# A change to a kernel

A Trainium2 kernel in raw Bass. Each change is traced through the code before it is run; then its result is given, and at the end why.

## The inputs

From the reference program:

~~~python
D_MODEL = 2048
BATCH = 1
SEQ = 256
DEPTH = 1
DEC_BATCH = 8
DEC_SEQ = 1
PAST_LEN = 2048
PAGE_SIZE = 128
S5_WIDTH = D_MODEL // 2
S5_GROUP = 16
S5_GROUPS = S5_WIDTH // S5_GROUP
S5_STATE = 64
HG_WIDTH = D_MODEL // 2
HG_HEAD_DIM = 128
HG_HEADS = HG_WIDTH // HG_HEAD_DIM
HG_CHUNK = 64
SPLIT_SIZES = (S5_WIDTH, HG_WIDTH, HG_WIDTH, HG_WIDTH, HG_WIDTH, D_MODEL, D_MODEL)
IN_COLS = sum(SPLIT_SIZES)
SPLIT_POINTS = tuple(np.cumsum(SPLIT_SIZES)[:-1].tolist())
N_GROUPS = 4
EXPERTS_PER_GROUP = 8
N_EXPERTS = N_GROUPS * EXPERTS_PER_GROUP
TOP_K = 2
D_EXPERT = 256
PLE_DIM = 256
DEEPNORM_ALPHA = (2 * DEPTH) ** 0.25
DEEPNORM_BETA = (8 * DEPTH) ** -0.25
LN_EPS = 1e-5
RMS_EPS = 1e-6
DT_MIN = 1e-3
DT_MAX = 1e-1
kernel_name = "s5_hgrn2_gated_parallel_hiermoe_decoder_step"
F32 = jnp.float32
~~~

The reference program's inputs, by name, type and shape:

~~~text
x_prompt: float32 [1, 256, 2048]
x_sample: float32 [8, 1, 2048]
p_prompt: float32 [1, 1, 256, 256]
p_sample: float32 [1, 8, 1, 256]
state_s5_re: float32 [1, 8, 64, 64]
state_s5_im: float32 [1, 8, 64, 64]
state_hgrn: float32 [1, 8, 8, 128, 128]
w_in: float32 [1, 2048, 9216]
s5_lambda_re: float32 [1, 64, 64]
s5_lambda_im: float32 [1, 64, 64]
s5_log_dt: float32 [1, 64]
s5_b_re: float32 [1, 64, 64, 16]
s5_b_im: float32 [1, 64, 64, 16]
s5_c_re: float32 [1, 64, 16, 64]
s5_c_im: float32 [1, 64, 16, 64]
s5_d: float32 [1, 1024]
s5_w_glu: float32 [1, 1024, 1024]
hg_lower_bounds: float32 [1, 1024]
hg_norm_gain: float32 [1, 128]
w_branch_a: float32 [1, 1024, 2048]
w_branch_b: float32 [1, 1024, 2048]
w_out: float32 [1, 2048, 2048]
ln1_gain: float32 [1, 2048]
ln1_bias: float32 [1, 2048]
w_group_router: float32 [1, 2048, 4]
b_group_router: float32 [1, 4]
w_expert_router: float32 [1, 2048, 32]
b_expert_router: float32 [1, 32]
w_exp_gate: float32 [1, 32, 2048, 256]
w_exp_up: float32 [1, 32, 2048, 256]
w_exp_down: float32 [1, 32, 256, 2048]
w_ple_proj: float32 [1, 256, 2048]
w_ple_gate: float32 [1, 2048, 2048]
ln2_gain: float32 [1, 2048]
ln2_bias: float32 [1, 2048]
~~~

## The kernel

This version passes the check below. Parts that the changes do not touch are left out, as marked.

~~~python
from contextlib import ExitStack
import numpy as np
import concourse.bass as bass
from concourse import mybir
F32 = mybir.dt.float32
F32R = mybir.dt.float32r
I32 = mybir.dt.int32
U32 = mybir.dt.uint32
ALU = mybir.AluOpType
ACT = mybir.ActivationFunctionType
AX_X = mybir.AxisListType.X
P = 128
D = 2048
KD = D // P
# ... lines 15 to 19 left out
KW = W // P
# ... lines 21 to 31 left out
PLANS = [[[0, 1, 2, 3], [4, 5, 6, 7]] + QUADS[:2] + PAIRS[4:6] + QUADS[2:]] + [PAIRS] * 4
# ... lines 33 to 42 left out
C_ID, C_LT, C_IO, C_MJ, C_MC, C_MB, C_CS = 0, 128, 256, 384, 388, 390, 392
# ... lines 44 to 46 left out
def shape_constants():
    r = np.arange(128)
    c = np.zeros((128, C_END), np.float32)
    c[:, C_ID:C_ID + 128] = np.eye(128)
# ... lines 51 to 64 left out
RD = 4
RH = 2
# ... lines 67 to 73 left out
def build(nc, t, outs):
    base = (nc.sbuf_base + 63) // 64 * 64
    end = nc.sbuf_usable_end
    R_CONST = base
    R_XT = R_CONST + 17920
# ... lines 79 to 81 left out
    R_RAW = R_GAB + 2 * KD * NT * 4
    R_HI = R_RAW + RD * 8192
    R_AR = R_HI + RH * 8192
    assert R_AR + 59520 <= end
    used_const = [R_CONST]
    def at(name, off, shape, dt=F32):
        return nc.alloc_sbuf_tensor_at(name, shape, dt, offset=off)
    def const(name, shape, dt=F32):
# ... lines 90 to 92 left out
        off = used_const[0]
        used_const[0] = off + (size + 31) // 32 * 32
        assert used_const[0] <= R_XT, name
        return at(name, off, shape, dt)
    ident = const("ident", [P, 128])
# ... lines 98 to 103 left out
    rowsel_at = used_const[0]
    rowsel = const("rowsel", [HG, HG, 128])
    masks_at = used_const[0]
    masks = const("masks", [P, 8, 128])
    dskip = const("dskip", [P, KW])
    gnorm = const("gnorm", [P, 1])
    lbraw = const("lbraw", [P, KW])
    lb = const("lb", [P, KW])
    oml = const("oml", [P, KW])
    sigtmp_at = used_const[0]
# ... lines 114 to 119 stand in the diff
    stats = const("stats", [P, 3, 4, 6])
    mv = const("mv", [P, 3, 2])
    rstd = const("rstd", [P, 3])
    nmr = const("nmr", [P, 3])
    XT = at("XT", R_XT, [P, KD, NT])
    U = at("U", R_Z, [P, KW, NT])
    Q = at("Q", R_Z + ZSZ, [P, KW, NT])
# ... lines 127 to 133 left out
    raw = at("raw", R_RAW, [P, RD, 2048])
    lo = at("lo", R_RAW, [P, RD, 2048], F32R)
    hi = at("hi", R_HI, [P, RH, 2048], F32R)
# ... lines 137 to 196 left out
    plebuf = at("plebuf", sigtmp_at, [P, 4, NT])
# ... lines 198 to 205 left out
    outh = at("outh", R_AR + 16384, [P, 2, 512], F32R)
    outl = at("outl", R_AR + 20480, [P, 2, 512], F32R)
    Xg = at("Xg", R_Z + 24576, [P, KD, 256])
    mslot = [at(f"mslot{n}", off, [P, 2048]) for n, off in enumerate(
        [R_GAB + 8192 * q for q in range(4)] + [R_RAW + 8192 * q for q in range(4)] + [R_HI, R_HI + 8192])]
    gsil = at("gsil", masks_at, [P, FE])
    hid = at("hid", masks_at + 1024, [P, FE])
# ... lines 213 to 219 stand in the diff
    lnrow = at("lnrow", R_AR + 45568, [KD, 2, 128])
    wsum = at("wsum", R_AR + 46720, [P, 2, 36])
    wall = at("wall", R_AR + 47264, [P, 2, 36])
    diag = at("diag", sigtmp_at, [P, 2, NT])
    spread_ln = at("spread_ln", R_AR + 16384, [P, 2, NT])
    small_at = [rowsel_at]
# ... lines 226 to 268 left out
    with ExitStack() as ctx:
# ... lines 270 to 272 left out
        s_const, s_id, s_vec = sem("const_loaded"), sem("identity_loaded"), sem("vectors_loaded")
        s_x = [sem("x_left_loaded"), sem("x_right_loaded")]
        s_par, s_bc = sem("s5_params_loaded"), sem("s5_bc_loaded")
        ln_ld, p_ld, r_ld, ln2_ld = sem("ln1_loaded"), sem("p_loaded"), sem("router_loaded"), sem("ln2_loaded")
        landed = [sem(f"chunk_landed{s}") for s in range(RD)]
        m_land = [sem(f"expert_chunk_landed{n}") for n in range(RM)]
        hi_done, lo_done, chunk_used = sem("high_done"), sem("low_done"), sem("chunk_used")
# ... lines 280 to 282 left out
        misc_ready = sem("side_bank_ready")
# ... lines 284 to 296 left out
        outT, st_out = sem("states_transposed"), sem("stores_done")
# ... lines 298 to 315 left out
        ple_sum, ple_sig = sem("ple_gate_summed"), sem("ple_sigmoid_done")
# ... lines 317 to 324 left out
        def chunk(n):
            def view(w, kq, cb, nk, nc_):
                return w[0, kq * nk * 128:(kq + 1) * nk * 128, cb * nc_:(cb + 1) * nc_].rearrange(
# ... lines 328 to 336 left out
            return view(t["w_out"], (n - N_O) % 4, (n - N_O) // 4, 4, 512)
        def ahead_of(n):
            return (n + 1,) if n + 1 < N_END else ()
        s5_at = {}
        for tau in range(NST):
            c = 12 + 2 * tau if tau < 10 else 32 + (tau - 10) * 4 // 5
# ... lines 343 to 352 stand in the diff
        first_block = [sum(len(b) for b in BLOCKS[:rnd]) for rnd in range(len(BLOCKS))]
        def block_of(rnd, g):
            for blk, groups in enumerate(BLOCKS[rnd]):
                if g in groups:
                    return blk, groups.index(g), g == groups[-1]
        def next_block(rnd, g):
# ... lines 359 to 361 left out
        def ple_places(cb, kqs):
            for kq in kqs:
                m_at["pg", cb, kq] = len(m_size)
# ... lines 365 to 375 left out
        for rnd, plan in enumerate(PLANS):
            for g, experts in enumerate(plan):
                for s in range(4):
# ... lines 379 to 381 left out
                    if rnd == 0 and g in PLE_AT:
                        ple_places(PLE_AT[g], PLE_SLICE.get(s, ()))
                if g:
                    down_places(rnd, g - 1)
            down_places(rnd, len(plan) - 1)
# ... lines 387 to 399 left out
        def side_read(eng, name):
            n, b, use = misc[name]
# ... lines 402 to 413 left out
        def _(pe):
            ring = [4, 5, 6, 7]
            def side(name):
# ... lines 417 to 419 left out
                misc[name] = (len(misc), b, uses[b])
# ... lines 421 to 425 left out
            def mm(out, w, x, start, stop):
                return nc.tensor.matmul(out, w, x, start=start, stop=stop)
            def mm3(out, wh, wl, xh, xl, start, stop):
                mm(out, wh, xh, start, False)
                mm(out, wh, xl, False, False)
                return mm(out, wl, xh, False, stop)
            pe.wait_ge(s_id, 16)
            for k in range(KD):
                if k % (KD // 2) == 0:
                    pe.wait_ge(s_x[k // (KD // 2)], 48)
                b = side(("x", k))
                for tt, (t0, tn) in enumerate(TOK):
# ... lines 438 to 445 stand in the diff
                        cols = slice(k * 512 + m * 128, k * 512 + (m + 1) * 128)
                        first, stop = kq == 0 and k == 0, last_kq and k == nk - 1
                        kx = kq * nk + k
                        if xh is None:
                            ins = mm(bank[m][:, 0:NT], raw[:, slot, cols], xraw[:, kx], first, stop)
                        else:
                            ins = mm3(bank[m][:, 0:NT], hi[:, hslot, cols], lo[:, slot, cols],
                                      xh[:, kx], xl[:, kx], first, stop)
                    if last_kq and m < 3:
                        ins.then_inc(acc_ready, 1)
                ins.then_inc(chunk_used, 1)
# ... lines 457 to 481 left out
            def hgrn(hg, p):
                H0 = hg * HG
                if p == 0:
                    for c in range(2):
                        b = side(("v", hg, c))
                        for hh in range(HG):
                            last = nc.tensor.transpose(b[:, hh * 128:(hh + 1) * 128],
                                                       IV[:, H0 + hh, c * 128:(c + 1) * 128], ident[:, :])
                        last.then_inc(misc_ready, 1)
                    pe.wait_ge(h_k, hg + 1)
                    for name, src, h0 in (("sv", IV, H0), ("sk", kk, 0)):
                        b = side((name, hg))
                        for hh in range(HG):
                            last = nc.tensor.transpose(b[0:NB, hh * 128:(hh + 1) * 128],
                                                       src[:, h0 + hh, T:NT], ident[:, :])
# ... lines 497 to 513 left out
                if p == 8:
                    pe.wait_ge(h_kts, hg + 1)
                    for c in range(2):
                        b = side(("k", hg, c))
                        for hh in range(HG):
                            last = nc.tensor.transpose(b[:, hh * 128:(hh + 1) * 128],
                                                       kt[:, 0, hh, c * 128:(c + 1) * 128], ident[:, :])
# ... lines 521 to 565 left out
            for c in range(N_GLU):
                if c == 1:
                    pe.wait_ge(dt_wide, 1)
                    b = side("par")
                    for i in range(3):
                        last = nc.tensor.transpose(b[:, 32 * i:32 * i + 32], parnat[:, i, :],
                                                   ident[0:32, 0:32])
                    last.then_inc(misc_ready, 1)
                if c == 5 or c == 6:
                    pe.wait_ge(blk_ready, c - 4)
                    for ri in range(2):
                        for half in range(2):
                            b = side((c, ri, half))
                            for q in range(4):
                                k = half * 4 + q
                                last = nc.tensor.transpose(
                                    b[:, q * 128:(q + 1) * 128],
                                    yblk[:, ri].rearrange("p t c -> p (t c)")[:, k * 128:(k + 1) * 128],
                                    ident[:, :])
                            last.then_inc(misc_ready, 1)
                if c == 7:
                    b = side("s")
                    for q in range(4):
                        last = nc.tensor.transpose(b[:, q * 128:(q + 1) * 128], snat[:, q // 2, q % 2, :],
                                                   ident[:, :])
# ... lines 591 to 610 left out
                for tau in s5_at.get(c, []):
# ... lines 612 to 614 left out
                if c == S5_END:
# ... lines 616 to 618 left out
                    b = side("fin")
                    for ri in range(2):
                        last = nc.tensor.transpose(b[0:NST, ri * 128:(ri + 1) * 128], fin[:, ri, :],
                                                   ident[:, :])
                    last.then_inc(misc_ready, 1)
                    b = side("xso")
                    for q in range(4):
# ... lines 626 to 633 stand in the diff
                    pe.wait_ge(lo_done, split_count(c) + 1)
# ... lines 635 to 641 stand in the diff
                    if n - n0 < parts[1]:
                        pe.wait_ge(a_lo, parts[0] + kq)
                    pe.wait_ge(lo_done, split_count(n) + 1)
                    dense_chunk(n, blk, 4, kq, kq == kqs - 1, xh, xl, None, n % RD, split_count(n) % RH)
                    if after is not None and kq == 1 and blk > blk0:
                        after(blk - blk0 - 1)
                if after is not None:
# ... lines 649 to 658 left out
            for k in range(2):
                for tt, (t0, tn) in enumerate(TOK):
                    last = nc.tensor.transpose(b2[k][:, t0:t0 + tn], ptok[0:tn, tt, k * 128:(k + 1) * 128],
                                               ident[0:tn, 0:tn])
# ... lines 663 to 665 left out
            for i in range(2):
                last = nc.tensor.transpose(b[:, i * KD:(i + 1) * KD], lnrow[:, i, :], ident[0:KD, 0:KD])
            last.then_inc(misc_ready, 1)
            def raw_logits(j):
# ... lines 670 to 674 left out
                for J in range(4 * j, 4 * j + 4):
                    last = mm(bank[7][0:36, 0:NT], wrr[:, J], XT[:, J], J == 0, J == KD - 1)
                if j == 3:
                    last.then_inc(logT_done, 1)
            def to_tokens(name, src, ready):
                def go(j):
                    pe.wait_ge(ready, j + 1)
                    for tt, (t0, tn) in enumerate(TOK):
                        b = side((name, j, tt))
                        for q in range(4):
                            last = nc.tensor.transpose(b[0:tn, q * 128:(q + 1) * 128],
                                                       src[:, 4 * j + q, t0:t0 + tn], ident[:, :])
# ... lines 687 to 689 left out
            dense(N_O, N_END, BLK_O, 4, MH, ML, to_tokens("h", XT, hpre), parts=(6, 4))
            def logits_by_token():
                b = side("log")
                pe.wait_ge(logT_read, 1)
                for tt, (t0, tn) in enumerate(TOK):
                    last = nc.tensor.transpose(b[0:tn, tt * 36:(tt + 1) * 36], logT[:, t0:t0 + tn],
                                               ident[0:36, 0:36])
# ... lines 697 to 731 left out
            def ple_gate(cb, kq):
                c = m_at["pg", cb, kq]
                m_landed(pe, c)
                if cb == 0 and kq == 0:
                    pe.wait_ge(ht_done, KD)
                for m in range(4):
                    if kq == 0:
                        banks_free(m)
                    for k in range(4):
                        last = mm(bank[m][:, 0:NT], mslot[c % RM][:, k * 512 + m * 128:k * 512 + (m + 1) * 128],
                                  HT[:, 4 * kq + k], kq == 0 and k == 0, kq == 3 and k == 3)
                    if kq == 3 and m < 3:
# ... lines 744 to 757 left out
            def ple_tokens(cb):
                pe.wait_ge(ple_mul, 4 * cb + 4)
                for tt, (t0, tn) in enumerate(TOK):
                    b = side(("ple", cb, tt))
                    for q in range(4):
                        last = nc.tensor.transpose(b[0:tn, q * 128:(q + 1) * 128], plebuf[:, q, t0:t0 + tn],
                                                   ident[:, :])
# ... lines 765 to 771 left out
            def rest(j):
                for tt, (t0, tn) in enumerate(TOK):
                    b = side(("rest", j, tt))
                    for q in range(4):
                        last = nc.tensor.transpose(b[0:tn, q * 128:(q + 1) * 128], HT[:, 4 * j + q, t0:t0 + tn],
                                                   ident[:, :])
                    last.then_inc(misc_ready, 1)
            def slots(rnd, g):
# ... lines 780 to 785 left out
                for tt, (t0, tn) in enumerate(TOK):
                    last = nc.tensor.transpose(b[:, t0:t0 + tn], sel[tt], ident[0:tn, 0:tn])
# ... lines 788 to 836 left out
            def gate_up(rnd, g, between):
# ... lines 838 to 847 left out
                for s in range(4):
                    slot = [m_at["g", rnd, g, s, i] for i in range(ne)]
# ... lines 850 to 854 left out
                    for i in range(ne):
                        m_landed(pe, slot[i])
                    for k in range(4):
                        kx = 4 * s + k
                        for i in range(ne):
                            rows = slice(width * i, width * (i + 1))
                            x = place_in_block * 128 + width * i
                            w = mslot[slot[i] % RM].rearrange("p (i k f) -> p k i f", k=4, i=2)
# ... lines 863 to 867 left out
            def down(rnd, g, after=None):
# ... lines 869 to 871 left out
                for h, (n0, n1) in enumerate(pieces(rnd, g)):
                    if after is not None and h:
                        for nb in range(*pieces(rnd, g)[h - 1]):
                            after(nb)
                    slot = [m_at["d", rnd, g, h, i] for i in range(ne)]
                    for i in range(ne):
                        m_landed(pe, slot[i])
                    for nb in range(n0, n1):
                        banks_free(nb)
                        for j in range(2):
                            for i in range(ne):
                                rows = slice(width * i, width * (i + 1))
                                at_ = (j * (n1 - n0) + nb - n0) * 512
                                last = mm(bank[nb][rows, :], hidT[:, j, rows],
                                          mslot[slot[i] % RM][:, at_:at_ + 512], j == 0, j == 1)
                                if nb == n1 - 1 and j == 1:
                                    last.then_inc(m_used, 1)
                if after is not None:
# ... lines 890 to 892 left out
            def turn(rnd, g):
                b = side(("hid", rnd, g))
                pe.wait_ge(hid_done, first_group[rnd] + g + 1)
                for j in range(2):
                    last = nc.tensor.transpose(b[:, j * 128:(j + 1) * 128], hid[:, j * 128:(j + 1) * 128],
                                               ident[:, :])
                last.then_inc(misc_ready, 1)
            def expert_round(rnd):
# ... lines 901 to 906 left out
                for g in range(groups):
                    nxt = next_block(rnd, g)
                    def between(s):
# ... lines 910 to 916 left out
                        if nxt is not None:
# ... lines 918 to 925 left out
                        if rnd == 0 and g in PLE_AT:
                            for kq in PLE_SLICE.get(s, ()):
                                ple_gate(PLE_AT[g], kq)
# ... lines 929 to 934 left out
                        ple_tokens(PLE_AT[g])
                    turn(rnd, g)
                for nb in range(4):
                    scatter(rnd, groups - 2, nb)
                down(rnd, groups - 1, lambda nb: scatter(rnd, groups - 1, nb))
            def norm_rows(again):
# ... lines 941 to 948 stand in the diff
            with pe.If(more > 0):
                for rnd in range(1, len(PLANS)):
                    expert_round(rnd)
                norm_rows(1)
        @block.sync
# ... lines 954 to 959 stand in the diff
                    sp.dma_start(craw[:, i], t[n][0].rearrange("(k g) c n -> (g c) k n", g=8)).then_inc(s_bc, 16)
# ... lines 961 to 971 stand in the diff
                sp.dma_start(rowsel[:, :, :], cc[0:HG, C_RS:C_RS + 512].rearrange("p (h n) -> p h n", h=HG)).then_inc(
# ... lines 973 to 995 stand in the diff
                sp.dma_start(raw[:, n % RD, :].rearrange("p (k n) -> p k n", k=c.shape[1]), c).then_inc(
                    landed[n % RD], 16)
            def slot_free(c):
                if c >= RM:
                    sp.wait_ge(m_used, c - RM + 1)
                elif c < 4:
                    sp.wait_ge(a_lo, 9)
                elif c < 8:
                    sp.wait_ge(chunk_used, N_END - RD + c - 4 + 1)
                else:
                    sp.wait_ge(chunk_used, N_END - RH + c - 8 + 1)
            def ple_load(cb, kqs):
                for kq in kqs:
                    c = m_at["pg", cb, kq]
                    slot_free(c)
                    sp.dma_start(mslot[c % RM].rearrange("p (k n) -> p k n", k=4),
                                 t["w_ple_gate"][0].rearrange("(k p) n -> p k n", p=P)[
                                     :, 4 * kq:4 * kq + 4, cb * 512:(cb + 1) * 512]).then_inc(m_land[c % RM], 16)
# ... lines 1014 to 1019 left out
            def expert_round(rnd):
                plan = PLANS[rnd]
                number = {}
                def expert(g, i):
                    e = plan[g][i]
                    return bass.ds(e if e < FIXED else number[g][i], 1)
                def gate_up_load(g, s):
                    for i in range(len(plan[g])):
# ... lines 1028 to 1034 left out
                def down_load(g):
                    for h, (n0, n1) in enumerate(pieces(rnd, g)):
                        for i in range(len(plan[g])):
# ... lines 1038 to 1043 left out
                for g in range(len(plan)):
                    if plan[g][0] >= FIXED:
                        sp.wait_ge(order_ready, 1)
                        number[g] = [sp.value_load(order[0:1, e:e + 1], min_val=0, max_val=NEXP - 1)
                                     for e in plan[g]]
                    for s in range(4):
                        gate_up_load(g, s)
                        if rnd == 0 and g in PLE_AT:
# ... lines 1052 to 1062 stand in the diff
                for tt, (t0, tn) in enumerate(TOK):
                    dst = outs[0][0, t0:t0 + tn, :] if tt < 2 else outs[1].rearrange("b a d -> (b a) d")
                    for half in range(2 if tt < 2 else 1):
                        cs = slice(1024 * half, 1024 * (half + 1)) if tt < 2 else slice(0, D)
                        sp.wait_ge(f_out, 6 * again + (2 * tt + half + 1 if tt < 2 else 6))
                        sp.dma_start(dst[:, cs], ynorm[0:tn, tt, cs]).then_inc(y_out, 16)
            store_rows(0)
# ... lines 1070 to 1079 left out
        def _(pool):
            def state_view(x, h):
                return x[0, :, h].rearrange("b k v -> k b v")
            for k in range(KD):
                side_read(pool, ("x", k))
                nc.gpsimd.tensor_tensor(XL[:, k, :], XT[:, k, :], XH[:, k, :].bitcast(F32),
# ... lines 1086 to 1099 left out
            for ri in range(2):
                pool.dma_start(outs[2 + ri].rearrange("a b (t g) n -> (a b t) (g n)", g=2),
                               finT[:, ri, :]).then_inc(st_out, 16)
            pool.wait_ge(outT, 2)
            for ri in range(2):
                pool.dma_start(outs[5 + ri][0].rearrange("(r b) (t g) n -> (b t) r (g n)", r=2, g=2),
                               xs[:, ri, :].rearrange("p (r n) -> p r n", r=2)).then_inc(st_out, 16)
# ... lines 1107 to 1109 left out
            for h in range(HEADS):
# ... lines 1111 to 1113 left out
                if h + 2 < HEADS:
                    pool.wait_ge(misc_ready, misc[("o", hg, hh)][0] + 1)
                    pool.wait_ge(h_sto[h % 2], 16 * (h // 2 + 1))
                    pool.dma_start(stS[:, h % 2], state_view(t["state_hgrn"], h + 2)).then_inc(h_stq[h % 2], 16)
                if hh == HG - 1:
                    pool.wait_ge(h_fin, hg + 1)
                    pool.dma_start(outs[4][0, 0, hg * HG:(hg + 1) * HG].rearrange("h k v -> k h v"),
                                   Sf[:, :, :]).then_inc(st_out, 16)
# ... lines 1122 to 1126 left out
            with nc.allow_non_contiguous_dma(reason="router columns, a feature on each partition"):
                pool.dma_start(wrr[:, :, 0:4], t["w_group_router"][0].rearrange("(k p) g -> p k g", p=P)).then_inc(
                    r_ld, 16)
                pool.dma_start(wrr[:, :, 4:36],
                               t["w_expert_router"][0].rearrange("(k p) g -> p k g", p=P)).then_inc(r_ld, 16)
            pool.dma_start(rbias[:, 0:4], t["b_group_router"].to_broadcast([P, 4])).then_inc(r_ld, 16)
            pool.dma_start(rbias[:, 4:36], t["b_expert_router"].to_broadcast([P, 32])).then_inc(r_ld, 16)
# ... lines 1134 to 1139 stand in the diff
                nc.gpsimd.memset(sels[:, buf, :].bitcast(F32), 0.0).then_inc(zeroed, 1)
            pool.wait_ge(flag_ready, 1)
            for tt in range(3):
                nc.gpsimd.memset(atok[:, tt, :], 0.0).then_inc(zeroed, 1)
            pool.wait_ge(st_out, 16 * 6)
            for i in range(2):
                pool.wait_ge(h_sto[i], 16 * 4)
        @block.scalar
        def _(act):
            def side(name):
                n, b, use = misc[name]
                act.wait_ge(misc_ready, n + 1)
                return bank[b], misc_read[b]
# ... lines 1153 to 1158 stand in the diff
                s = split_count(n)
                act.wait_ge(landed[n % RD], 16 * (n // RD + 1))
                if s >= RH:
                    prev = n - RH if n - RH >= N_GLU or n < N_GLU else 4 * SPLIT_IN - RH + (n - N_GLU)
                    act.wait_ge(chunk_used, prev + 1)
                nc.scalar.activation(hi[:, s % RH, :], raw[:, n % RD, :], ACT.Copy).then_inc(hi_done, 1)
            def hgrn(hg, p):
                if p == 0:
                    for n, name in enumerate((("v", hg, 0), ("v", hg, 1), ("sv", hg), ("sk", hg))):
                        b, read = side(name)
                        if n < 2:
                            nc.scalar.activation(vtok[:, n].rearrange("p h v -> p (h v)"), b[:, :],
                                                 ACT.Copy).then_inc(read, 1)
                        else:
                            nc.scalar.activation((svtok, sktok)[n - 2][:, :], b[0:NB, :], ACT.Copy).then_inc(
                                read, 1)
                if p == 8:
                    for c in range(2):
                        b, read = side(("k", hg, c))
                        nc.scalar.activation(ktok[:, c].rearrange("p h v -> p (h v)"), b[:, :],
                                             ACT.Copy).then_inc(read, 1)
                if p == 9:
                    b, read = side(("S", hg, 0))
                    nc.scalar.activation(S0[:, :, :].rearrange("p h v -> p (h v)"), b[:, :],
                                         ACT.Copy).then_inc(read, 1)
                if 11 <= p <= 14:
                    hh = p - 11
                    b, read = side(("o", hg, hh))
                    nc.scalar.activation(O4[:, hh, :], b[:, 0:NT], ACT.Copy)
                    nc.scalar.activation(sq[:, hh, :], b[:, 0:NT], ACT.Square).then_inc(read, 1)
# ... lines 1189 to 1195 stand in the diff
                    high(c + 1)
                if c == 1:
                    act.wait_ge(ang_ready, 1)
                    nc.scalar.activation(par[:, 5], par[:, 4], ACT.Abs).then_inc(abs_done, 1)
                    nc.scalar.activation(par[:, 3], par[:, 3], ACT.Exp).then_inc(trig_done, 1)
                    act.wait_ge(lb_diff, 1)
                    nc.scalar.activation(lbraw[:, :], lbraw[:, :], ACT.Exp).then_inc(lb_exp, 1)
# ... lines 1203 to 1206 left out
                if c == 5 or c == 6:
                    for ri in range(2):
                        for half in range(2):
                            b, read = side((c, ri, half))
                            dst = (BBT, CT)[c - 5][:, ri, half * 4:half * 4 + 4, :].rearrange("p k n -> p (k n)")
                            nc.scalar.activation(dst, b[:, :], ACT.Copy,
                                                 scale=-1.0 if c == 6 and ri else 1.0).then_inc(read, 1)
                if c == 7:
                    b, read = side("s")
                    nc.scalar.activation(sT[:, :, :].rearrange("p r n -> p (r n)"), b[:, :], ACT.Copy).then_inc(
# ... lines 1217 to 1220 left out
                for hg, p in hg_at.get(c, []):
                    hgrn(hg, p)
                if c % 4 == 3:
                    for m in range(4):
# ... lines 1225 to 1239 left out
                        nc.scalar.activation(dst, src, ACT.Copy if z in (0, 3) else ACT.Sigmoid).then_inc(
                            acc_read[m], 1)
            def bulk(xh, xraw, ready):
                act.wait_ge(*ready)
                nc.scalar.activation(xh, xraw, ACT.Copy).then_inc(a_hi, 1)
            high(N_GLU)
            act.wait_ge(h_done, 1)
            act.wait_ge(st_out, 16 * 6)
# ... lines 1248 to 1250 left out
            for n in range(N_GLU, N_END):
                for ahead in ahead_of(n):
                    high(ahead)
# ... lines 1254 to 1267 left out
                if n == N_O:
                    for k in range(2):
                        b, read = side(f"p{k}")
                        nc.scalar.activation(pT[:, k, :], b[:, 0:NT], ACT.Copy).then_inc(read, 1)
                def to_htok(j):
                    for tt, (t0, tn) in enumerate(TOK):
                        b, read = side(("h", j, tt))
                        act.wait_ge(stat_done, 3 * j + tt + 1)
                        nc.scalar.activation(by_feature(htok[0:tn, tt, :])[:, 32 * j:32 * j + 32, :],
                                             b[0:tn, :].rearrange("p (f k) -> p f k", k=KD),
                                             ACT.Copy).then_inc(read, 1)
# ... lines 1279 to 1283 left out
                if n == N_END - 1:
                    to_htok(3)
                    act.wait_ge(logT_done, 1)
                    nc.scalar.activation(logT[:, :], bank[7][0:36, 0:NT], ACT.Copy).then_inc(logT_read, 1)
# ... lines 1288 to 1300 left out
            nc.scalar.activation(hS[0:NB], by_k(htok[0:NB, 2, :]), ACT.Copy).then_inc(h_high, 1)
            for tt in range(2):
                nc.scalar.activation(hH[:, tt], by_k(htok[:, tt, :]), ACT.Copy).then_inc(h_high, 1)
            act.wait_ge(ln_ld, 64)
            def features():
                for k in range(KD):
                    if k % 8 == 0:
                        act.wait_ge(ht_mul, 2 + k // 8 * 2)
                    nc.scalar.activation(HT[:, k, :], XT[:, k, :], ACT.Identity, bias=lnk[:, 1, k:k + 1],
                                         scale=lnk[:, 0, k:k + 1]).then_inc(ht_done, 1)
            def ple_sigmoid(cb):
                if cb:
                    act.wait_ge(misc_ready, misc["ple", cb - 1, 2][0] + 1)
# ... lines 1314 to 1319 left out
            def slots(rnd, g):
                b, read = side(("st", rnd, g))
                nc.scalar.activation(SelT[:, g % 2, :], b[:, 0:NT], ACT.Copy).then_inc(read, 1)
# ... lines 1323 to 1325 left out
                for i in range(ne):
                    rows = slice(width * i, width * (i + 1))
                    last = nc.scalar.activation(combg[rows, g % 2:g % 2 + 1], b[rows, i:i + 1], ACT.Copy)
# ... lines 1329 to 1337 left out
            def store(rnd, g):
                for nb in range(4):
                    down_done(act, rnd, g, nb)
                    if nb >= 2:
                        act.wait_ge(misc_ready, misc["sc", rnd, g, nb - 2, 2][0] + 1)
                    elif first_group[rnd] + g:
                        act.wait_ge(misc_ready, misc[("sc", *group_before(rnd, g), nb + 2, 2)][0] + 1)
                    else:
                        act.wait_ge(sel_ready, 2)
                    nc.scalar.activation(outh[:, nb % 2, :], bank[nb][:, :], ACT.Copy).then_inc(out_high, 1)
# ... lines 1348 to 1350 left out
            def turn(rnd, g):
                b, read = side(("hid", rnd, g))
                nc.scalar.activation(hidT[:, :, :].rearrange("p j s -> p (j s)"), b[:, 0:256], ACT.Copy).then_inc(
                    read, 1)
            def expert_round(rnd):
# ... lines 1356 to 1360 left out
                for g in range(groups):
                    nxt = next_block(rnd, g)
                    early = 6 if nxt is not None else 0
# ... lines 1364 to 1373 left out
                    for u in range(early, 8 if nxt is not None else early):
# ... lines 1375 to 1380 left out
            def norm_rows(again):
                for r in range(8):
# ... lines 1383 to 1385 left out
                    nc.scalar.activation(ln2[:, r // 4, (r % 4) * 512:(r % 4 + 1) * 512], b[:, :],
                                         ACT.Copy).then_inc(read, 1)
# ... lines 1388 to 1401 left out
        def _(dve):
# ... lines 1403 to 1410 left out
            def side(name):
                n, b, use = misc[name]
                dve.wait_ge(misc_ready, n + 1)
                return bank[b], misc_read[b]
            def low(n):
                s = split_count(n)
                dve.wait_ge(hi_done, s + 1)
                v.tensor_tensor(lo[:, n % RD, :], raw[:, n % RD, :], hi[:, s % RH, :].bitcast(F32),
                                ALU.subtract).then_inc(lo_done, 1)
            v.memset(ones[:, :], 1.0).then_inc(s_ones, 1)
            for k in range(KD):
# ... lines 1422 to 1427 stand in the diff
                settle()
                link(v.tensor_tensor(oml[:, :], oml[:, :], lbraw[:, :], ALU.mult))
                settle()
                link(v.tensor_tensor(lb[:, :], oml[:, :], oml[:, :], ALU.subtract))
                settle()
                link(v.tensor_scalar(oml[:, :], lb[:, :], -1.0, 1.0, ALU.mult, ALU.add))
# ... lines 1434 to 1503 left out
            def last_powers(i):
                w = LEVELS[-1]
                if i == 0:
                    dve.wait_ge(tab_done, 4 * (len(LEVELS) - 1))
                cr = Pr[:, :, w - 1:w].to_broadcast([P, NST, w])
                ci = Pi[:, :, w - 1:w].to_broadcast([P, NST, w])
                dst, x, y, op = ((Pr, cr, ci, ALU.subtract), (Pi, ci, cr, ALU.add))[i]
                new = dst[:, :, w:2 * w]
                link(v.tensor_tensor(ptmp[:, :, :], Pr[:, :, 0:w], x, ALU.mult))
                link(v.tensor_tensor(new, Pi[:, :, 0:w], y, ALU.mult))
                settle()
                link(v.tensor_tensor(new, ptmp[:, :, :], new, op))
                settle()
# ... lines 1517 to 1579 left out
            def s5_y(k):
                if k == 0:
                    dve.wait_ge(s_vec, 48)
                b, read = side(("y", k))
                v.scalar_tensor_tensor(out=U[:, k, :], in0=U[:, k, :], scalar=dskip[:, k:k + 1],
# ... lines 1585 to 1642 left out
            def spread(hg, hh):
                side_read(dve, ("sv", hg))
                v.tensor_tensor(svblk[:, :, :],
                                svtok[:, hh * 128:(hh + 1) * 128].unsqueeze(1).to_broadcast([NB, NB, 128]),
                                ident[0:NB, 0:NB].unsqueeze(2).to_broadcast([NB, NB, 128]),
                                ALU.mult).then_inc(h_blk, 1)
            def hgrn(hg, p):
                H0 = hg * HG
                if p == 0:
# ... lines 1652 to 1663 left out
                    if hg:
                        dve.wait_ge(st_out, 16 * 5)
# ... lines 1666 to 1722 left out
                if p == 15:
                    for hh in range(HG):
                        b, read = side(("rb", hg, hh))
                        h = H0 + hh
                        v.scalar_tensor_tensor(out=O4[:, hh, :], in0=O4[:, hh, :], scalar=gnorm[:, 0:1],
                                               in1=b[:, 0:NT], op0=ALU.mult, op1=ALU.mult).then_inc(read, 1)
                        side_read(dve, ("rb", hg, hh))
                        link(v.tensor_tensor(G[:, h, :], G[:, h, :], O4[:, hh, :], ALU.mult))
# ... lines 1731 to 1737 stand in the diff
                if c == 0:
                    dve.wait_ge(dt_exp, 1)
                    v.tensor_copy(parnat[:, 2, :].rearrange("t (g n) -> t g n", g=2),
                                  dtn[:, :].unsqueeze(2).to_broadcast([NST, 2, 64])).then_inc(dt_wide, 1)
                if c == 1:
                    params_1()
                    dve.wait_ge(s_vec, 48)
                    v.tensor_tensor(lbraw[:, :], lbraw[:, :], lbraw[:, :], ALU.subtract).then_inc(lb_diff, 1)
                if c == 2:
                    params_2()
                if c == 3:
                    dve.wait_ge(s_const, 16 * 5)
                    input_matrix()
                if c == 5:
                    output_matrix()
                if c == 8:
# ... lines 1754 to 1761 stand in the diff
                        s5_y(tau // 4 - 1)
                if c == S5_END:
                    s5_y(KW - 1)
                    b, read = side("fin")
                    v.tensor_copy(finT[:, :, :].rearrange("p r n -> p (r n)"), b[0:NST, 0:256]).then_inc(read, 1)
                    side_read(dve, "fin")
                    v.memset(told, 0.0).then_inc(outT, 1)
# ... lines 1769 to 1772 left out
                for hg, p in hg_at.get(c, []):
                    hgrn(hg, p)
# ... lines 1775 to 1782 left out
            low(N_GLU)
# ... lines 1784 to 1942 left out
            def select(rnd, blk):
                plan = PLANS[rnd]
                groups = BLOCKS[rnd][blk]
                if blk >= 2:
                    dve.wait_ge(misc_ready, misc["cg", rnd, BLOCKS[rnd][blk - 2][-1]][0] + 1)
                n, width = 128 * len(groups), 128 // len(plan[groups[0]])
                ne = n // width
                buf, es = blk % 2, slice(plan[groups[0]][0], plan[groups[0]][0] + ne)
# ... lines 1951 to 1969 left out
            for n in range(N_GLU, N_END):
                for ahead in ahead_of(n):
                    low(ahead)
# ... lines 1973 to 2013 left out
                if N_O <= n and (n - N_O) % 4 == 3:
                    for m in range(4):
                        J = n - N_O - 3 + m
                        summed(dve, BLK_O + J // 4, m)
                        v.scalar_tensor_tensor(out=XT[:, J, :], in0=XT[:, J, :], scalar=ALPHA,
# ... lines 2019 to 2065 left out
            def diagonals():
                for i, scalar in enumerate((rstd, nmr)):
                    for tt, (t0, tn) in enumerate(TOK):
                        last = v.tensor_scalar(diag[0:tn, i, t0:t0 + tn], ident[0:tn, 0:tn], scalar[0:tn, tt:tt + 1],
# ... lines 2070 to 2075 left out
            def h_lows():
                dve.wait_ge(h_high, 3)
                dve.wait_ge(misc_ready, misc["ga", 0, 0, 7][0] + 1)
# ... lines 2079 to 2088 left out
            def features():
                for i in range(2):
                    side_read(dve, ("spread", i))
                for half in range(2):
                    x = XT[:, 8 * half:8 * half + 8, :]
# ... lines 2094 to 2106 left out
            def ple_add(cb):
                for tt, (t0, tn) in enumerate(TOK):
                    b, read = side(("ple", cb, tt))
                    cs = slice(cb * 512, (cb + 1) * 512)
                    v.tensor_tensor(atok[0:tn, tt, cs], atok[0:tn, tt, cs], b[0:tn, :], ALU.add).then_inc(read, 1)
                for tt in range(3):
                    side_read(dve, ("ple", cb, tt))
# ... lines 2114 to 2158 left out
            def expert_round(rnd):
                groups = len(PLANS[rnd])
                if rnd:
# ... lines 2162 to 2167 left out
                    dve.wait_ge(misc_ready, misc["cg", rnd - 1, len(PLANS[rnd - 1]) - 1][0] + 1)
                    select(rnd, 0)
                    select(rnd, 1)
                for g in range(groups):
# ... lines 2172 to 2179 left out
                    if nxt is not None and nxt + 1 < len(BLOCKS[rnd]):
# ... lines 2181 to 2255 left out
_INS = ["x_prompt", "x_sample", "p_prompt", "p_sample", "state_s5_re", "state_s5_im", "state_hgrn", "w_in",
        "s5_lambda_re", "s5_lambda_im", "s5_log_dt", "s5_b_re", "s5_b_im", "s5_c_re", "s5_c_im", "s5_d",
        "s5_w_glu", "hg_lower_bounds", "hg_norm_gain", "w_branch_a", "w_branch_b", "w_out", "ln1_gain",
        "ln1_bias", "w_group_router", "b_group_router", "w_expert_router", "b_expert_router", "w_exp_gate",
        "w_exp_up", "w_exp_down", "w_ple_proj", "w_ple_gate", "ln2_gain", "ln2_bias"]
# ... lines 2261 to 2275 left out
~~~

## The check

Each version is built for the chip and then run in the instruction-level simulator with its race detector on. The run must end, and the outputs must be finite and agree with the reference within bounds. A version can fail by a data race, a semaphore race, a deadlock, NaN or inf, wrong values, a read of memory that it has not written, or a refusal by the build. The simulator fills memory that was never written with NaN and refuses most reads of bytes that still belong to an earlier tile. The race detector takes semaphore waits and drains, with what follows from them, as order. Queue order serves between TensorE's matmuls and transposes, except in the row-tile case below; on another engine it does not order a compute instruction's write after an earlier compute instruction's read, whatever the distance. It also counts as data races, when nothing orders them, two engines on one PSUM bank and 32-partition quadrant, reads included; two matmuls from different row tiles of one tiling mode into one bank and quadrant; and two Pool instructions in which different Q7 cores both read or both write the same 16 partitions, the cores being counted from each operand's start partition. A wait on an engine's compute instruction covers its earlier compute instructions. Most reads of SBUF or PSUM bytes last written under another tensor's name are refused, padding included.

## Change 1, to the kernel above

~~~diff
--- before.py
+++ after.py
@@ -114,6 +114,7 @@
     sigtmp = const("sigtmp", [P, 2, NT])
     xs = const("xs", [P, 2, 256])
     fin = const("fin", [P, 2, NST])
+    finT_at = used_const[0]
     finT = const("finT", [NST, 2, 128])
     ab = const("ab", [P, 2, NST])
     mag = const("mag", [P, NST])
@@ -213,7 +214,7 @@
     hidT = at("hidT", masks_at + 2048, [P, 2, 128])
     combg = at("combg", masks_at + 3072, [P, 2])
     ln2 = at("ln2", R_Z + 24576, [P, 2, D])
-    ln2row = at("ln2row", sigtmp_at, [8, 512])
+    ln2row = at("ln2row", finT_at, [16, 256])
     ynorm = at("ynorm", R_GAB, [P, 3, D])
     logT = at("logT", R_Z + 40960, [36, NT])
     wrb = at("wrb", R_AR + 43264, [P, KD, 36])
@@ -343,10 +344,12 @@
             s5_at.setdefault(c, []).append(tau)
         S5_END = 32 + 21 * 4 // 5 + 1
         hg_at = {}
-        steps = [0, 1, 1.7, 2.4, 3.1, 3.8, 4.5, 5.2, 6, 6, 6.8, 7.4, 8, 8.6, 9.2, 10]
+        steps = [0, 1, 1.75, 2.5, 3.25, 4, 4.75, 5.25, 5.75, 6.25, 6.75, 7.5, 8.25, 9, 9.75, 10.5]
+        hg_quarter = {}
         for hg in range(2):
             for p, at_ in enumerate(steps):
                 hg_at.setdefault(S5_END + 1 + int(at_ + 11 * hg), []).append((hg, p))
+                hg_quarter[hg, p] = int(4 * at_) % 4
         misc = {}
         uses = {4: 0, 5: 0, 6: 0, 7: 0}
         first_group = [sum(len(p) for p in PLANS[:rnd]) for rnd in range(len(PLANS))]
@@ -438,8 +441,10 @@
                     last = nc.tensor.transpose(b[:, t0:t0 + tn], xtok[0:tn, tt, k * 128:(k + 1) * 128],
                                                ident[0:tn, 0:tn])
                 last.then_inc(misc_ready, 1)
-            def dense_chunk(n, blk, nk, kq, last_kq, xh, xl, xraw, slot, hslot):
+            def dense_chunk(n, blk, nk, kq, last_kq, xh, xl, xraw, slot, hslot, ahead=None):
                 for m in range(4):
+                    if ahead is not None:
+                        ahead(m)
                     if kq == 0 and blk >= 1:
                         pe.wait_ge(acc_read[m], blk)
                     for k in range(nk):
@@ -626,8 +631,10 @@
                         last = nc.tensor.transpose(b[:, q * 128:(q + 1) * 128],
                                                    xs[:, q // 2, (q % 2) * 128:(q % 2 + 1) * 128], ident[:, :])
                     last.then_inc(misc_ready, 1)
-                for hg, p in hg_at.get(c, []):
-                    hgrn(hg, p)
+                def steps_of_quarter(m):
+                    for hg, p in hg_at.get(c, []):
+                        if hg_quarter[hg, p] == m:
+                            hgrn(hg, p)
                 if c < 4:
                     pe.wait_ge(xt_done, 4 * c + 4)
                 if is_split(c):
@@ -635,7 +642,7 @@
                     dense_chunk(c, c // 4, 4, c % 4, c % 4 == 3, XH, XL, None, c % RD, split_count(c) % RH)
                 else:
                     pe.wait_ge(landed[c % RD], 16 * (c // RD + 1))
-                    dense_chunk(c, c // 4, 4, c % 4, c % 4 == 3, None, None, XT, c % RD, 0)
+                    dense_chunk(c, c // 4, 4, c % 4, c % 4 == 3, None, None, XT, c % RD, 0, steps_of_quarter)
             def dense(n0, n1, blk0, kqs, xh, xl, after=None, parts=(0, 0)):
                 for n in range(n0, n1):
                     kq, blk = (n - n0) % kqs, blk0 + (n - n0) // kqs
@@ -941,8 +948,10 @@
                 pe.wait_ge(ln2_ld, 32)
                 for r in range(8):
                     b = side(("row", again, r))
-                    mm(b[:, :], ident[0:8, r:r + 1].to_broadcast([8, 128]), ln2row[:, :], True, True).then_inc(
-                        misc_ready, 1)
+                    for q in range(2):
+                        last = mm(b[:, q * 256:(q + 1) * 256], ident[0:16, 2 * r + q:2 * r + q + 1].to_broadcast([16, 128]),
+                                  ln2row[:, :], True, True)
+                    last.then_inc(misc_ready, 1)
             expert_round(0)
             pe.wait_ge(flag_ready, 1)
             more = pe.value_load(flag[0:1, 0:1], min_val=0, max_val=1)
@@ -954,6 +963,11 @@
         def _(sp):
             cc = t["consts"]
             def small_inputs():
+                with nc.allow_non_contiguous_dma(reason="three short vectors, a feature on each partition"):
+                    sp.dma_start(dskip[:, :], t["s5_d"][0].rearrange("(k p) -> p k", p=P)).then_inc(s_vec, 16)
+                    sp.dma_start(lbraw[:, :], t["hg_lower_bounds"][0].rearrange("(k p) -> p k", p=P)).then_inc(
+                        s_vec, 16)
+                    sp.dma_start(gnorm[:, :], t["hg_norm_gain"][0].rearrange("(k p) -> p k", p=P)).then_inc(s_vec, 16)
                 for i, n in enumerate(("s5_b_re", "s5_b_im")):
                     sp.dma_start(braw[:, i], t[n][0].rearrange("(t g) n c -> (g n) t c", g=2)).then_inc(s_bc, 16)
                 for i, n in enumerate(("s5_c_re", "s5_c_im")):
@@ -961,11 +975,6 @@
                 for i, n in enumerate(("state_s5_re", "state_s5_im")):
                     sp.dma_start(snat[:, i], t[n][0].rearrange("(r b) (t g) n -> (b t) r (g n)", r=2, g=2)).then_inc(
                         s_bc, 16)
-                with nc.allow_non_contiguous_dma(reason="three short vectors, a feature on each partition"):
-                    sp.dma_start(dskip[:, :], t["s5_d"][0].rearrange("(k p) -> p k", p=P)).then_inc(s_vec, 16)
-                    sp.dma_start(lbraw[:, :], t["hg_lower_bounds"][0].rearrange("(k p) -> p k", p=P)).then_inc(
-                        s_vec, 16)
-                    sp.dma_start(gnorm[:, :], t["hg_norm_gain"][0].rearrange("(k p) -> p k", p=P)).then_inc(s_vec, 16)
                 sp.dma_start(lowtri[:, :], cc[:, C_LT:C_LT + 128]).then_inc(s_const, 16)
                 sp.dma_start(iota[:, :], cc[:, C_IO:C_IO + 128]).then_inc(s_const, 16)
                 sp.dma_start(small[:, :], cc[:, C_MJ:C_MJ + 24]).then_inc(s_const, 16)
@@ -973,23 +982,19 @@
                     s_const, 16)
                 sp.dma_start(masks[:, :, :], cc[:, C_MASK:C_END].rearrange("p (h n) -> p h n", h=8)).then_inc(
                     s_const, 16)
+            sp.dma_start(ident[:, :], cc[:, C_ID:C_ID + 128]).then_inc(s_id, 16)
             for i in range(2):
                 cs = slice(i * D // 2, (i + 1) * D // 2)
                 sp.dma_start(xtok[:, 0:2, cs], t["x_prompt"][0][:, cs].rearrange("(t p) d -> p t d", p=P)).then_inc(
                     s_x[i], 32)
                 sp.dma_start(xtok[0:NB, 2, cs], t["x_sample"].rearrange("b a d -> (b a) d")[:, cs]).then_inc(
                     s_x[i], 16)
-            sp.dma_start(ident[:, :], cc[:, C_ID:C_ID + 128]).then_inc(s_id, 16)
             sp.dma_start(dtn[:, :], t["s5_log_dt"][0].rearrange("(t g) -> t g", g=2)).then_inc(s_par, 16)
             for i, n in enumerate(("s5_lambda_re", "s5_lambda_im")):
                 sp.dma_start(parnat[:, i, :], t[n][0].rearrange("(t g) n -> t (g n)", g=2)).then_inc(s_par, 16)
-            sp.wait_ge(s_x[0], 48)
             for n in range(N_END):
-                if n == 1:
+                if n == 3:
                     small_inputs()
-                    sp.wait_ge(s_x[1], 48)
-                if n == 2:
-                    sp.wait_ge(landed[0], 16)
                 if n >= RD:
                     sp.wait_ge(chunk_used, n - RD + 1)
                 c = chunk(n)
@@ -1052,11 +1057,6 @@
                             ple_load(PLE_AT[g], PLE_SLICE.get(s, ()))
                     if g:
                         down_load(g - 1)
-                    if rnd == 0 and g == len(plan) - 1:
-                        sp.wait_ge(misc_ready, misc["ple", 3, 2][0] + 1)
-                        for i, n in enumerate(("ln2_gain", "ln2_bias")):
-                            sp.dma_start(ln2row[4 * i:4 * i + 4, :], t[n][0].rearrange("(r n) -> r n", r=4)).then_inc(
-                                ln2_ld, 16)
                 down_load(len(plan) - 1)
             expert_round(0)
             def store_rows(again):
@@ -1134,6 +1134,9 @@
             for i, n in enumerate(("ln1_gain", "ln1_bias")):
                 pool.dma_start(ln1[:, i, :], t[n][0].rearrange("(p k) -> p k", p=P)).then_inc(ln_ld, 16)
                 pool.dma_start(lnrow[:, i, :], t[n][0].rearrange("(k p) -> k p", p=P)).then_inc(ln_ld, 16)
+            pool.wait_ge(st_out, 16 * 4)
+            for i, n in enumerate(("ln2_gain", "ln2_bias")):
+                pool.dma_start(ln2row[8 * i:8 * i + 8, :], t[n][0].rearrange("(r n) -> r n", r=8)).then_inc(ln2_ld, 16)
             pool.wait_ge(chunk_used, N_END)
             nc.gpsimd.memset(hS[:, :, :].bitcast(F32), 0.0).then_inc(zeroed, 1)
             for buf in range(2):
@@ -1153,6 +1156,9 @@
             for k in range(KD):
                 b, read = side(("x", k))
                 nc.scalar.activation(XH[:, k, :], b[:, 0:NT], ACT.Copy).then_inc(xh_done, 1)
+                if k == 7:
+                    act.wait_ge(landed[0], 16)
+                    nc.scalar.activation(hi[:, 0, :], raw[:, 0, :], ACT.Copy).then_inc(hi_done, 1)
             act.wait_ge(s_par, 48)
             nc.scalar.activation(dtn[:, :], dtn[:, :], ACT.Exp).then_inc(dt_exp, 1)
             def high(n):
@@ -1189,7 +1195,6 @@
                 if p == 14:
                     act.wait_ge(h_ms, hg + 1)
                     nc.scalar.activation(rr[:, 1, :], rr[:, 0, :], ACT.Sqrt).then_inc(h_sqrt, 1)
-            high(0)
             for c in range(N_GLU):
                 blk = c // 4
                 if c + 1 < 4 * SPLIT_IN:
@@ -1422,6 +1427,8 @@
                 b, read = side(("x", k))
                 dve.wait_ge(xh_done, k + 1)
                 v.tensor_copy(XT[:, k, :], b[:, 0:NT]).then_inc(read, 1)
+                if k == 9:
+                    low(0)
             def lower_bounds():
                 dve.wait_ge(lb_exp, 1)
                 link(v.reciprocal(oml[:, :], lbraw[:, :]))
@@ -1731,7 +1738,6 @@
                     settle()
                     if hg == 1:
                         v.memset(told, 0.0).then_inc(h_done, 1)
-            low(0)
             for c in range(N_GLU):
                 if c + 1 < 4 * SPLIT_IN:
                     low(c + 1)
@@ -1754,8 +1760,8 @@
                     spread_u()
                 if c == 9:
                     sample_states()
-                if c in (7, 10):
-                    last_powers((c - 7) // 3)
+                if c in (10, 11):
+                    last_powers(c - 10)
                 for tau in s5_at.get(c, []):
                     s5(tau)
                     if tau % 4 == 1 and tau > 4:
~~~

### Trace

1. Hunks in order.
 - `finT_at` records the offset of `finT`.
 - `ln2row` goes from `[8, 512]` at `sigtmp_at` to `[16, 256]` at `finT_at`.
 - `steps` is re-timed, and `hg_quarter` holds the quarter of a chunk for each HGRN step.
 - `dense_chunk` gains `ahead(m)`; PE issues HGRN steps between the m banks, only in the unsplit branch.
 - `norm_rows` uses two 256-column matmuls per bank.
 - SP: the three vectors go first in `small_inputs`, `ident` goes first of all, waits on `s_x[0]`, `s_x[1]` and `landed[0]` vanish, and `small_inputs` moves from n == 1 to n == 3. SP's ln2 load is removed.
 - Pool loads ln2 after `st_out` 64.
 - ACT makes the high half of chunk 0 at k == 7, and DVE runs `low(0)` at k == 9.
 - `last_powers` moves from chunks 7 and 10 to chunks 10 and 11.

2. Does the new `ln2row` fit over `finT`? `finT` is `[NST, 2, 128]`: 1024 bytes per partition. `[16, 256]` fp32 is also 1024 bytes. Neighbours: `sigtmp` takes 2·264·4 = 2112 bytes, `xs` 2048, `fin` 256, so `finT` begins at `sigtmp_at` + 4416. `plebuf` is 4·264·4 = 4224 bytes and `diag` 2112. Both end before 4416, so the PLE traffic that the old load had to wait out cannot touch the new place.

3. Is the load ordered after the reads of `finT`? The reader is Pool's own store `finT[:, ri, :]).then_inc(st_out, 16)`. Six stores share `st_out`: two of `finT`, two of `xs`, two of `Sf`. `pool.wait_ge(st_out, 16 * 4)` stands after all six have been issued, so the number alone could be reached by `xs` and `Sf` completions while a `finT` store is outstanding. The Trainium skill's DMA page says that DMAs through one engine are not ordered in completion, so the concern is real.
 It is tested against earlier waits. In the head loop, Pool does `pool.wait_ge(h_fin, hg + 1)` before the second `Sf` store. In the second HGRN half, DVE does `dve.wait_ge(st_out, 16 * 5)` at p == 0; only five stores can have been issued by then, so 80 means that all five landed. `h_fin` at 2 announces the second half's `Sf`, which comes after that p == 0. Its increment stands in left-out lines, but the single `Sf` buffer is what the wait of 80 protects. Pool therefore knows of all five before it reaches the new wait. The 64 is already met, and the sixth store cannot be what meets it.

4. Are the contents and the matmul right? Gain goes to rows 0 to 7, bias to 8 to 15, 256 values each. For r = 0, rows 0 and 1 are gain 0 to 511; r = 4 takes rows 8 and 9, bias 0 to 511; r = 7 takes 14 and 15. ACT copies into `ln2[:, r // 4, (r % 4) * 512 ...]`, which agrees. The stationary operand is `ident[0:16, 2 * r + q:...]` broadcast to `[16, 128]`, and the moving operand is 16 partitions by 256. Both matmuls start a group in one bank. The PSUM page says that a first matmul clears bits and not data, and neither half accumulates later, so the q = 0 half stays. `misc_ready` rises once, on the second. `ln2_ld` gets 2·16 = 32, as `pe.wait_ge(ln2_ld, 32)` asks. No printed line overwrites `ln2row` before `norm_rows(1)`.

5. SP without its waits. Chunks 0 to 3 go to four different `raw` slots with four semaphores; n = 4 waits `chunk_used` 1. Did the removed waits guard `xtok`? Those on `s_x` only waited for its arrival, not for PE's reading, and PE still waits `s_x` at 48 for each half. Whatever chunk 0 or `small_inputs` wrote was therefore already unordered against PE's reads of `xtok`; overlap there would not have passed. `ident` still raises `s_id` to 16. The vectors keep `s_vec` at 48, and the `s_const` order is unchanged.

6. Early high and low halves. SP issues chunk 0 without waiting for compute, so ACT's `act.wait_ge(landed[0], 16)` ends. ACT writes `hi[:, 0]` and raises `hi_done` to 1. DVE at k == 9 runs `low(0)`, which waits `hi_done` 1 and writes `lo[:, 0]`. `split_count(0)` is 0, the same slot as before. DVE's k = 8 waits `xh_done` 9, so ACT has passed the high half. PE's transposes stall on their ring until readers advance, and no reader waits on a later transpose: no cycle.
 Does the earlier `hi` write meet `xtok`, still being read by PE for k above 7? The old `high(0)` came after all sixteen copies. The place of `xtok` is in left-out lines; the printed `hi` is at `R_HI`, and nothing printed puts `xtok` there. This stays the weakest point.

7. HGRN steps by quarter. S5_END is 32 + 16 + 1 = 49. Steps of hg 0 fall from chunk 50 (0) to 60 (10.5, quarter 2), of hg 1 from 61 to 71 (21.5). The last chunk equals the old one, 50 + 21. Quarters rise with p inside a chunk, for example 4 and 4.75 in chunk 54 are quarters 0 and 3, so PE keeps the order. Each value times 4 is an integer, so no step is lost by rounding.
 The split branch has no `ahead`. Would a step be dropped there? `high` splits only chunks below `4 * SPLIT_IN` in this loop; the constant is left out. The formula `4 * SPLIT_IN - RH + (n - N_GLU)` separates that end from N_GLU, which suggests that late chunks are unsplit.

8. Deadlock between quarters. ACT runs chunk c's steps, then at c % 4 == 3 drains the banks, which needs PE to finish chunk c. A danger would be PE in such a chunk awaiting a step that ACT or DVE holds in chunk c + 1. Boundaries after chunks 51, 59, 63 and 67 split the steps at the same p as before. Only chunk 55 changes: p = 8 (5.75) is now in it and p = 9 is in 56. PE at p = 8 waits `h_kts` and transposes `kt`; ACT reads `("k", hg, c)` at its own p == 8, in chunk 55. Nothing printed needs p = 9. At kq == 0, `acc_read[m]` depends on the drain of the previous chunk, already reachable. Side banks are 4 to 7 and accumulators 0 to 3, so neither first-matmul bits nor banks are shared.

9. `last_powers`. It runs at chunks 10 and 11; the first `s5` is at 12 + 2·0 = 12. Call 0 still precedes call 1 and both read only `0:w`. Call 1 formerly ran at 10, after `sample_states` at 9, so `ptmp` is usable there; DVE reaches both before `s5(0)`.

10. Weighing. No fault is established. The riskiest new access is Pool's write of `ln2row` over `finT`, closed by `dve.wait_ge(st_out, 16 * 5)` followed by `pool.wait_ge(h_fin, hg + 1)`. The residue is the unseen place of `xtok` and the value of `SPLIT_IN`. The forecast is that the version passes.

Verdict before the run: it passes the check (chance of passing: 80 in 100).

### Result

The version passed the check. It also gave the right result on a Trainium2 chip.

## Why change 1 passed

A near version failed with a data race:

~~~text
RaceCondition: Single-core race (core 0)
WRITE(plebuf_138) without proper synchronization with prior op WRITE(ln2row_164) that updates ln2_loaded to 16, but this WRITE only waited on ln2_loaded >= 0. The prior op is SDMA packets on SWDGE queue 0 (qPoolDynamic) engines 0,1,2,3 (#32 on engine 0).
Prior Instruction I-24910 :  PL DMACopy wait:S[stores_done]>=64 out=[dt.float32@ln2row_164_set:[[512, 4], [1, 512]]] in=[dt.float32@in_ln2_gain_set:[[512, 4], [1, 512]]] queue=qPoolDynamic mode=Copy oob_is_err=True cce_op=AluOpType.bypass single_packet=False ant_dge_precooked=False  update:S[ln2_loaded]+=16
[cut]
~~~

From that version to this one:

~~~diff
--- before.py
+++ after.py
@@ -113,7 +113,7 @@
     sigtmp_at = used_const[0]
     sigtmp = const("sigtmp", [P, 2, NT])
-    xs_at = used_const[0]
     xs = const("xs", [P, 2, 256])
     fin = const("fin", [P, 2, NST])
+    finT_at = used_const[0]
     finT = const("finT", [NST, 2, 128])
     ab = const("ab", [P, 2, NST])
@@ -215,5 +215,5 @@
     combg = at("combg", masks_at + 3072, [P, 2])
     ln2 = at("ln2", R_Z + 24576, [P, 2, D])
-    ln2row = at("ln2row", xs_at, [8, 512])
+    ln2row = at("ln2row", finT_at, [16, 256])
     ynorm = at("ynorm", R_GAB, [P, 3, D])
     logT = at("logT", R_Z + 40960, [36, NT])
@@ -949,6 +949,8 @@
                 for r in range(8):
                     b = side(("row", again, r))
-                    mm(b[:, :], ident[0:8, r:r + 1].to_broadcast([8, 128]), ln2row[:, :], True, True).then_inc(
-                        misc_ready, 1)
+                    for q in range(2):
+                        last = mm(b[:, q * 256:(q + 1) * 256], ident[0:16, 2 * r + q:2 * r + q + 1].to_broadcast([16, 128]),
+                                  ln2row[:, :], True, True)
+                    last.then_inc(misc_ready, 1)
             expert_round(0)
             pe.wait_ge(flag_ready, 1)
@@ -1135,5 +1137,5 @@
             pool.wait_ge(st_out, 16 * 4)
             for i, n in enumerate(("ln2_gain", "ln2_bias")):
-                pool.dma_start(ln2row[4 * i:4 * i + 4, :], t[n][0].rearrange("(r n) -> r n", r=4)).then_inc(ln2_ld, 16)
+                pool.dma_start(ln2row[8 * i:8 * i + 8, :], t[n][0].rearrange("(r n) -> r n", r=8)).then_inc(ln2_ld, 16)
             pool.wait_ge(chunk_used, N_END)
             nc.gpsimd.memset(hS[:, :, :].bitcast(F32), 0.0).then_inc(zeroed, 1)
~~~

The easiest place to break is the ln2 load, which moved to Pool and now runs before the PLE gate writes `plebuf`. In the kernel before the change, SP held it back with `sp.wait_ge(misc_ready, misc["ple", 3, 2][0] + 1)`. Now only the address separates the two, `ln2row = at("ln2row", finT_at, [16, 256])`. From `sigtmp_at`, `plebuf` covers bytes 0 to 4224. `sigtmp` (2112), `xs` (2048) and `fin` (256) put `finT` at 4416.

The near version used `xs_at`, bytes 2112 to 4160, under planes 2 and 3 of `plebuf`. Its message names exactly that pair: a `plebuf` write that waited on `ln2_loaded` only for 0, against the Pool DMA I-24910 writing gain into `ln2row`. It does not say which instruction wrote `plebuf`. The deciding rule comes from the message and the task's check: overlapping writes by a DMA and another engine need an order that comes from semaphore waits or drains, and queue or program position gives none between the two.

The new bytes were `finT`'s, still to be stored. DVE's `dve.wait_ge(st_out, 16 * 5)` comes before the sixth store can be issued, so all five earlier stores have landed; Pool passes `pool.wait_ge(h_fin, hg + 1)` before it loads.

The trace in hindsight. The outcome was reached by the real cause. Step 2 decided it: 4224 bytes of `plebuf` end below `finT` at 4416, recounted. Step 3 closed the reuse of `finT` soundly, five stores at 80, though the `h_fin` increment is in left-out lines. Step 6 rested on the unseen place of `xtok`, step 7 on the unseen `SPLIT_IN`, and step 8 on unprinted waits around p = 9. The pass shows no race, dropped step or deadlock from these in the checked run.

To carry over. When a load is moved ahead of a phase and its wait is dropped, add up in bytes every buffer laid over the destination that the phase writes, and check that the former owner's stores have landed.
